# A change to a kernel

A Trainium2 kernel in raw Bass for eight cores. Each change is traced through the code before it is run; then its result is given, and at the end why.

## The reference

~~~python
import math
import jax, jax.numpy as jnp
from jax import lax
import numpy as np
D_MODEL = 2048
BATCH = 1
SEQ = 16384
DEPTH = 1
DEC_BATCH = 4
DEC_SEQ = 2048
PAST_LEN = 128
ATTN_WIDTH = D_MODEL // 2
HEAD_DIM = 64
N_HEADS = ATTN_WIDTH // HEAD_DIM
POOL_WIDTH = D_MODEL - ATTN_WIDTH
POOL_WINDOWS = (2, 4, 8, 16)
N_POOL_GROUPS = len(POOL_WINDOWS)
POOL_GROUP = POOL_WIDTH // N_POOL_GROUPS
DILATED_PATTERNS = ((128, 1), (512, 4), (2048, 16))
D_FF = 4 * D_MODEL
IN_WIDTH = 3 * ATTN_WIDTH + POOL_WIDTH
EPS = 1e-6
NEG = -1e30
kernel_name = "hybrid_dilated_attn_multiscale_pool_encoder"
def _rmsnorm(x, g):
    xf = x.astype(jnp.float32)
    y = xf * lax.rsqrt(jnp.mean(xf * xf, axis=-1, keepdims=True) + EPS)
    return (y * g.astype(jnp.float32)).astype(x.dtype)
def _alibi_slopes(n_heads):
    return jnp.asarray([2.0 ** (-8.0 * (h + 1) / n_heads) for h in range(n_heads)], dtype=jnp.float32)
def _block_size(L, r):
    bs = 1
    while bs * 2 <= r and L % (bs * 2) == 0:
        bs *= 2
    return bs
def _dilated_branch(q, k, v, slopes, window, dilation):
    B, T, H, Dh = q.shape
    d = dilation
    r = window // (2 * d)
    L = T // d
    bs = _block_size(L, r)
    nb = -(-r // bs)
    nblk = L // bs
    Kw = (2 * nb + 1) * bs
    pad = nb * bs
    def split(a):
        return a.reshape(B, L, d, H, Dh).transpose(0, 2, 3, 1, 4)
    qb = split(q).astype(jnp.float32).reshape(B, d, H, nblk, bs, Dh)
    kp = jnp.pad(split(k), ((0, 0), (0, 0), (0, 0), (pad, pad), (0, 0)))
    vp = jnp.pad(split(v), ((0, 0), (0, 0), (0, 0), (pad, pad), (0, 0)))
    idx = jnp.arange(nblk)[:, None] * bs + jnp.arange(Kw)[None, :]
    kw = kp[:, :, :, idx, :].astype(jnp.float32)
    vw = vp[:, :, :, idx, :].astype(jnp.float32)
    s = jnp.einsum('bchnqe,bchnke->bchnqk', qb, kw)
    qpos = jnp.arange(nblk)[:, None] * bs + jnp.arange(bs)[None, :]
    kpos = idx - pad
    dist = jnp.abs(qpos[:, :, None] - kpos[:, None, :])
    valid = (dist <= r) & (kpos[:, None, :] >= 0) & (kpos[:, None, :] < L)
    bias = -slopes[:, None, None, None] * (dist * d).astype(jnp.float32)[None]
    s = jnp.where(valid[None, None, None], s + bias[None, None], NEG)
    m = jnp.max(s, axis=-1, keepdims=True)
    p = jnp.exp(s - m)
    den = jnp.sum(p, axis=-1, keepdims=True)
    o = jnp.einsum('bchnqk,bchnke->bchnqe', p, vw) / den
    lse = (m + jnp.log(den))[..., 0]
    o = o.reshape(B, d, H, L, Dh).transpose(0, 3, 1, 2, 4).reshape(B, T, H, Dh)
    lse = lse.reshape(B, d, H, L).transpose(0, 3, 1, 2).reshape(B, T, H)
    return o, lse
def _dilated_attention(q, k, v):
    slopes = _alibi_slopes(q.shape[2])
    outs, lses = [], []
    for window, dil in DILATED_PATTERNS:
        o, lse = _dilated_branch(q, k, v, slopes, window, dil)
        outs.append(o)
        lses.append(lse)
    w = jax.nn.softmax(jnp.stack(lses, axis=0), axis=0)
    out = jnp.sum(w[..., None] * jnp.stack(outs, axis=0), axis=0)
    return out.astype(q.dtype)
def _multiscale_pool(u, pool_w, pool_scale):
    B, T, C = u.shape
    uf = u.astype(jnp.float32)
    cs = jnp.concatenate([jnp.zeros((B, 1, C), jnp.float32), jnp.cumsum(uf, axis=1)], axis=1)
    ug = uf.reshape(B, T, N_POOL_GROUPS, POOL_GROUP)
    csg = cs.reshape(B, T + 1, N_POOL_GROUPS, POOL_GROUP)
    t = jnp.arange(T)
    outs = []
    for g, w in enumerate(POOL_WINDOWS):
        lo = jnp.clip(t - w // 2, 0, T)
        hi = jnp.clip(t + w // 2, 0, T)
        ssum = csg[:, hi, g, :] - csg[:, lo, g, :]
        cnt = (hi - lo).astype(jnp.float32)[None, :, None]
        outs.append(ssum / cnt - ug[:, :, g, :])
    pooled = jnp.stack(outs, axis=2)
    y = jnp.einsum('btgc,gcd->btgd', pooled, pool_w.astype(jnp.float32)).reshape(B, T, C)
    return (y * pool_scale.astype(jnp.float32)).astype(u.dtype)
def _layer(x, ln1_g, w_in, pool_w, pool_scale, w_out, ln2_g, w1, w2):
    B, T, _ = x.shape
    h = _rmsnorm(x, ln1_g)
    proj = h @ w_in
    q = proj[..., :ATTN_WIDTH].reshape(B, T, N_HEADS, HEAD_DIM) * (HEAD_DIM ** -0.5)
    k = proj[..., ATTN_WIDTH:2 * ATTN_WIDTH].reshape(B, T, N_HEADS, HEAD_DIM)
    v = proj[..., 2 * ATTN_WIDTH:3 * ATTN_WIDTH].reshape(B, T, N_HEADS, HEAD_DIM)
    u = proj[..., 3 * ATTN_WIDTH:]
    attn = _dilated_attention(q, k, v).reshape(B, T, ATTN_WIDTH)
    pool = _multiscale_pool(u, pool_w, pool_scale)
    x = x + jnp.concatenate([attn, pool], axis=-1) @ w_out
    h = _rmsnorm(x, ln2_g)
    x = x + jnp.square(jax.nn.relu(h @ w1)) @ w2
    return x
def _trunk(x, ln1_g, w_in, pool_w, pool_scale, w_out, ln2_g, w1, w2, final_g):
    for l in range(DEPTH):
        x = _layer(x, ln1_g[l], w_in[l], pool_w[l], pool_scale[l], w_out[l], ln2_g[l], w1[l], w2[l])
    return _rmsnorm(x, final_g)
def setup_inputs(seed: int = 0) -> dict:
    key = jax.random.key(seed)
    ks = jax.random.split(key, 11)
    f32 = jnp.float32
    x_prompt = jax.random.normal(ks[0], (BATCH, SEQ, D_MODEL), f32)
    x_sample = jax.random.normal(ks[1], (DEC_BATCH, DEC_SEQ, D_MODEL), f32)
    ln1_g = 1.0 + 0.02 * jax.random.normal(ks[2], (DEPTH, D_MODEL), f32)
    w_in = jax.random.normal(ks[3], (DEPTH, D_MODEL, IN_WIDTH), f32) * D_MODEL ** -0.5
    pool_w = jax.random.normal(ks[4], (DEPTH, N_POOL_GROUPS, POOL_GROUP, POOL_GROUP), f32) * POOL_GROUP ** -0.5
    pool_scale = 1.0 + 0.1 * jax.random.normal(ks[5], (DEPTH, POOL_WIDTH), f32)
    w_out = jax.random.normal(ks[6], (DEPTH, D_MODEL, D_MODEL), f32) * D_MODEL ** -0.5
    ln2_g = 1.0 + 0.02 * jax.random.normal(ks[7], (DEPTH, D_MODEL), f32)
    w1 = jax.random.normal(ks[8], (DEPTH, D_MODEL, D_FF), f32) * D_MODEL ** -0.5
    w2 = jax.random.normal(ks[9], (DEPTH, D_FF, D_MODEL), f32) * D_FF ** -0.5
    final_g = 1.0 + 0.02 * jax.random.normal(ks[10], (D_MODEL,), f32)
    return {"x_prompt": x_prompt, "x_sample": x_sample, "ln1_g": ln1_g, "w_in": w_in,
            "pool_w": pool_w, "pool_scale": pool_scale, "w_out": w_out, "ln2_g": ln2_g,
            "w1": w1, "w2": w2, "final_g": final_g}
def reference(x_prompt, x_sample, ln1_g, w_in, pool_w, pool_scale, w_out, ln2_g, w1, w2, final_g):
    y_prompt = _trunk(x_prompt, ln1_g, w_in, pool_w, pool_scale, w_out, ln2_g, w1, w2, final_g)
    y_sample = _trunk(x_sample, ln1_g, w_in, pool_w, pool_scale, w_out, ln2_g, w1, w2, final_g)
    return (y_prompt, y_sample)
~~~

## The kernel

This version passes the check below. Parts that the changes do not touch are left out, as marked.

~~~python
import contextlib
import numpy as np
import concourse.bass as bass
import concourse.mybir as mybir
from concourse.bass_utils import run_bass_kernel_spmd
F32 = mybir.dt.float32
BF16 = mybir.dt.bfloat16
U8 = mybir.dt.uint8
AF = mybir.ActivationFunctionType
ALU = mybir.AluOpType
D = 2048
DFF = 8192
EPS = 1e-6
NCORES = 8
NROW = 5120
NOWN = 3072
VW = 1536
ENGS = ("pe", "act", "dve", "pool", "sp")
EPOCH = 16000
KB = 1024
FAR = 60000.0
class Op:
    __slots__ = ("eng", "fn", "dma", "waits", "marked", "sem", "val", "semkey", "seq", "clk",
                 "idx", "prio", "burst", "need", "users", "missing", "ready", "start", "end")
    def __init__(self, eng, fn, dma, semkey):
        self.eng, self.fn, self.dma, self.semkey = eng, fn, dma, semkey
        self.waits = []
        self.marked = False
        self.sem = None
        self.val = 0
        self.seq = 0
        self.clk = None
        self.need = set()
        self.users = []
def free_size(ap):
    n = 1
    for _, k in list(ap.ap)[1:]:
        n *= k
    return n
class Cost:
    def __init__(self, eng):
        self.eng = eng
        self.ns = 0.0
        self.land = 0.0
    def _vec(self, out, ins):
        n = free_size(out)
        if self.eng == "pool":
            self.ns = 100.0 + 2.25 * n
            return
        psum = any(x.tensor.name == "ps" for x in ins)
        half = all(_DTSIZE[x.dtype] == 2 for x in [out, *ins]) and not psum
        dims = max(len(list(x.ap)) for x in [out, *ins])
        per = 0.53 if half and dims < 5 else (1.7 if dims > 3 and psum else 1.06)
        self.ns = 150.0 + per * n
    def matmul(self, out, lhsT, rhs, start, stop, skip_group_check):
        n = free_size(rhs)
        self.ns = max(64.0, n / 2.4 + 3.0) * (4.2 if _DTSIZE[rhs.dtype] == 4 else 1.0)
    def activation(self, out, in_, func, scale=1.0):
        self.ns = 190.0 + 0.83 * free_size(out) + (0.0 if isinstance(scale, float) else 90.0)
    def tensor_tensor(self, out, in0, in1, op):
        self._vec(out, [in0, in1])
    def scalar_tensor_tensor(self, out, in0, scalar, in1, op0, op1):
        self._vec(out, [in0, in1])
    def tensor_scalar(self, out, in0, scalar1, scalar2, op0, op1=None):
        self._vec(out, [in0])
    def tensor_copy(self, out, in_):
        self._vec(out, [in_])
    def tensor_reduce(self, out, in_, op, axis):
        self._vec(in_, [in_])
    def memset(self, ap, value):
        self.ns = 150.0 + free_size(ap)
    def dma_start(self, out, in_):
        n = 1
        for _, k in list(in_.ap):
            n *= k
        run = list(out.ap)[-1][1] * _DTSIZE[out.dtype]
        self.land = n * max(_DTSIZE[in_.dtype], _DTSIZE[out.dtype]) / 300.0 * (1.4 if run < 512 else 1.0)
        self.ns = 700.0 if self.eng == "pool" else 400.0
class Sched:
    MARGIN = {"pe": 230.0, "act": 160.0, "dve": 150.0, "pool": 150.0}
    def __init__(self, nc):
        self.nc = nc
        self.ops = []
        self.last_w = {}
        self.readers = {}
        self.range = {}
        self.alias = None
        self.last_dma = {}
        self.urgent = False
        self.burst = None
    def reg(self, key, off, nbytes, p0=0, p1=128):
        assert self.alias is None and key not in self.range, key
        self.range[key] = (off, off + nbytes, p0, p1)
    def freeze(self):
        self.alias = {}
        items = list(self.range.items())
        for k, (a, b, p, q) in items:
            self.alias[k] = tuple(k2 for k2, (a2, b2, p2, q2) in items
                                  if k2 != k and a < b2 and a2 < b and p < q2 and p2 < q)
    def op(self, eng, fn, reads=(), writes=(), dma=False, semkey=None):
# ... lines 101 to 121 left out
        for r in reads:
            self.readers.setdefault(r, []).append(o)
        for r in writes:
            self.last_w[r] = o
            self.readers[r] = []
        self.ops.append(o)
        return o
    def pe(self, fn, reads=(), writes=()):
        return self.op("pe", fn, reads, writes)
    def act(self, fn, reads=(), writes=()):
        return self.op("act", fn, reads, writes)
    def dve(self, fn, reads=(), writes=()):
        return self.op("dve", fn, reads, writes)
    def evict(self, eng, fn, reads, writes):
        o = self.op(eng, fn, reads, writes)
        o.prio = (0, o.idx)
    def pool(self, fn, reads=(), writes=()):
        return self.op("pool", fn, reads, writes)
    def dma(self, eng, out, in_, reads=(), writes=(), semkey=None):
        if semkey is None:
            semkey = writes[0]
        return self.op(eng, lambda e: e.dma_start(out=out, in_=in_), reads, writes,
                       dma=True, semkey=semkey)
    def plan(self):
        cost = {e: Cost(e) for e in ENGS}
        for o in self.ops:
            o.missing = len(o.need)
            o.ready = 0.0
            for d in o.need:
                d.users.append(o)
        open_ = {e: [] for e in ENGS}
        for o in self.ops:
            if o.missing == 0:
                open_[o.eng].append(o)
        free = {e: 0.0 for e in ENGS}
        wire = 0.0
# ... lines 158 to 161 left out
        while True:
# ... lines 163 to 186 left out
            stale.add(e)
            order.append(o)
            for u in o.users:
                if u.eng == e and not o.dma:
# ... lines 191 to 199 left out
                if u.missing == 0:
                    open_[u.eng].append(u)
                    stale.add(u.eng)
        assert len(order) == len(self.ops)
        self.ops = order
    def place_waits(self):
        count = {}
        known_of = {e: {} for e in ENGS}
        for o in self.ops:
            eng = o.eng
            clockkey = ("dma", o.semkey) if o.dma else eng
            count[clockkey] = o.seq = count.get(clockkey, 0) + 1
            known = known_of[eng]
            best = {}
            for d in o.need:
                if d.eng == "pe" and eng == "pe" and not d.dma:
                    continue
                dk = ("dma", d.semkey) if d.dma else d.eng
                if known.get(dk, 0) < d.seq and (dk not in best or best[dk].seq < d.seq):
                    best[dk] = d
            keep = [(dk, d) for dk, d in best.items()
                    if not any(d2 is not d and d2.clk.get(dk, 0) >= d.seq for d2 in best.values())]
            for dk, d in keep:
                d.marked = True
                o.waits.append(d)
                for k, v in d.clk.items():
                    if known.get(k, 0) < v:
                        known[k] = v
                if known.get(dk, 0) < d.seq:
                    known[dk] = d.seq
            o.clk = dict(known)
            o.clk[clockkey] = max(o.clk.get(clockkey, 0), o.seq)
    def emit(self):
        nc = self.nc
# ... lines 234 to 237 left out
        def get_sem(key):
            if key not in sems:
                sems[key] = stack.enter_context(nc.semaphore("s%d" % len(sems)))
            return sems[key]
# ... lines 242 to 255 left out
        for o in self.ops:
            per[o.eng].append(o)
        def run(name, eng):
            for o in per[name]:
                for d in o.waits:
                    eng.wait_ge(d.sem, d.val)
                ins = o.fn(eng)
                if o.marked:
                    ins.then_inc(o.sem, 16 if o.dma else 1)
            if name == "sp":
                for o in final.values():
                    eng.wait_ge(o.sem, o.val)
        with nc.Block() as block:
            @block.tensor
            def _(e):
                run("pe", e)
            @block.scalar
            def _(e):
                run("act", e)
            @block.vector
            def _(e):
                run("dve", e)
            @block.gpsimd
            def _(e):
                run("pool", e)
            @block.sync
            def _(e):
                run("sp", e)
        stack.close()
_DTSIZE = {F32: 4, BF16: 2}
def class_of(r):
    return 4 * (r % 4) + r // 4
def build_program():
    nc = bass.Bass("TRN2", target_bir_lowering=False)
    def din(name, shape, dt=F32):
        return nc.dram_tensor(name, list(shape), dt, kind="ExternalInput").ap()
    xT = din("xT", [10 * 128, 16 * 512]).rearrange("(b p) (k t) -> b p k t", p=128, t=512)
    xh_d = din("xh", [128, 16 * 48])
    wk_d = din("wk", [8 * 128, 2048])
    wq_d = din("wq", [8 * 128, 2048])
    wu_d = din("wu", [8 * 128, 2048])
    wv_d = din("wv", [2 * 128, 16 * 512])
    wo_d = din("wo", [16 * 128, 2048])
    w1_d = din("w1", [64 * 128, 2048])
    w2_d = din("w2", [64 * 128, 2048])
    pw_d = din("pw", [128, 4 * 2 * 256])
    cols_d = din("cols", [128, 64])
    base_d = din("base", [3 * 128, 1216])
    er_d = din("er", [128, 3 * 4 * 16])
    yT = nc.dram_tensor("yT", [3 * 128, 16 * 1024], F32, kind="ExternalOutput").ap()
    yT = yT.rearrange("(u p) (m t) -> u p m t", p=128, t=1024)
    def scratch(name, shape, dt):
        return nc.dram_tensor(name, list(shape), dt).ap()
    KT = scratch("KT", [1024, NROW], BF16)
    VA = scratch("VA", [NROW, VW], BF16)
    QT = scratch("QT", [3 * 1024, 1024], BF16)
    HT = scratch("HT", [3 * 128, 16 * 1024], BF16).rearrange("(u p) (k t) -> u p k t", p=128, t=1024)
    AO = scratch("AO", [3 * 128, 8 * 1024], BF16).rearrange("(u p) (k t) -> u p k t", p=128, t=1024)
    R1 = scratch("R1", [128, NOWN], F32)
    S = Sched(nc)
    stack = contextlib.ExitStack()
    ARENA = 203 * KB
    arena = stack.enter_context(nc.sbuf_tensor("arena", [128, ARENA], U8))
    ones = stack.enter_context(nc.sbuf_tensor("ones", [128, 128], F32))
    cols = stack.enter_context(nc.sbuf_tensor("cols_sb", [128, 64], F32))
    er = stack.enter_context(nc.sbuf_tensor("er_sb", [128, 3 * 4 * 16], F32))
    hTh = stack.enter_context(nc.sbuf_tensor("hTh", [128, 16 * 48], BF16))
    uh = stack.enter_context(nc.sbuf_tensor("uh", [128, 8 * 48], F32))
    rsh = stack.enter_context(nc.sbuf_tensor("rsh", [128, 48], F32))
    rcol = [stack.enter_context(nc.sbuf_tensor("rcol%d" % i, [128, 4], F32)) for i in range(2)]
    ps = stack.enter_context(nc.psum_tensor("ps", [128, 4096], F32))
    g1c, g2c, gfc, psc = cols[:, 0:16], cols[:, 16:32], cols[:, 32:48], cols[:, 48:56]
    def tile(key, off, shape, dt, p0=0, p1=128):
        n = _DTSIZE[dt]
        for s in shape:
            n *= s
        assert off % 4 == 0 and off + n <= ARENA, (key, off, n)
        if key is not None:
            S.reg(key, off, n, p0, p1)
        a = arena[:, off:off + n].bitcast(dt)
        if len(shape) == 2:
            a = a.rearrange("p (a b) -> p a b", b=shape[1])
        elif len(shape) == 3:
            a = a.rearrange("p (a b c) -> p a b c", b=shape[1], c=shape[2])
        return a
    def bank(b):
        return ps[:, 512 * b:512 * b + 512]
    bank_rr = [0]
    bank_set = [list(range(8))]
    def next_bank():
        bank_rr[0] += 1
        return bank_set[0][bank_rr[0] % len(bank_set[0])]
    wk = [tile(("wk", m), 4 * KB * m, [16, 128], BF16) for m in range(8)]
    wv = []
    for n in range(2):
        for h in range(2):
            S.reg(("wv", n, h), 32 * KB + 16 * KB * n + 8 * KB * h, 8 * KB)
        wv.append(tile(None, 32 * KB + 16 * KB * n, [16, 512], BF16))
    wq = [tile(("wq", m), 64 * KB + 4 * KB * m, [16, 128], BF16) for m in range(8)]
    hT = []
    for i in range(2):
        for k in range(16):
            S.reg(("hT", i, k), 96 * KB + 16 * KB * i + KB * k, KB)
        hT.append(tile(None, 96 * KB + 16 * KB * i, [16, 512], BF16))
    NXS = 3
    xs = [tile(("xs", i), 128 * KB + 8 * KB * i, [4, 512], F32) for i in range(NXS)]
    sq = [tile(("sq", i), 152 * KB + 4 * KB * i, [1024], F32) for i in range(2)]
    acc = tile("acc", 160 * KB, [1024], F32)
    acc2 = acc[:, 0:512]
    rsB = [tile(("rsB", i), 166 * KB + 2 * KB * i, [512], F32) for i in range(2)]
    stk = [tile(("stk", i), 170 * KB + 4 * KB * i, [4, 512], BF16) for i in range(2)]
    stq = []
    for m in range(8):
        S.reg(("stq", m), 178 * KB + 2 * KB * m, 2 * KB)
    stq = tile(None, 178 * KB, [8, 1024], BF16)
    stv = [tile(("stv", i), 194 * KB + 3 * KB * i, [8, 192], BF16) for i in range(2)]
    xhs = tile("xhs", 200 * KB, [16, 48], F32)
    x0q = tile("x0q", 178 * KB, [4, 512], F32)
    xk = tile(None, 0, [16, 1024], BF16)
    h2 = xk
    for k in range(16):
        S.reg(("xk", k), 2 * KB * k, 2 * KB)
    yq = []
    for q in range(4):
        off = 32 * KB + 16 * KB * q
        for k in range(4):
            for j in range(4):
                S.reg(("y", 4 * q + k, j), off + 4 * KB * k + KB * j, KB)
        yq.append(tile(None, off, [4, 1024], F32))
    def y_ap(m, t0, n):
        return yq[m // 4][:, m % 4, t0:t0 + n]
    def y_res(m, t0, n):
        return [("y", m, j) for j in range(t0 // 256, (t0 + n) // 256)]
    NWR = 8
    wr = [tile(("wr", i), 96 * KB + 4 * KB * i, [16, 128], BF16) for i in range(NWR)]
    NW1, NW2 = 4, 6
    w1r = [tile(("w1r", i), 96 * KB + 4 * KB * i, [16, 128], BF16) for i in range(NW1)]
    w2r = [tile(("w2r", i), ((112 + 4 * i) if i < 4 else (144 + 4 * (i - 4))) * KB, [2048], BF16)
           for i in range(NW2)]
    w2x = [tile(("w2r", 6 + i), (168 + 4 * i) * KB, [2048], BF16) for i in range(2)]
    def w2_slot(n):
        l = n % 64
        i = l % NW2 if l < 60 else (6, 7, 0, 1)[l - 60]
        return i, (w2r + w2x)[i]
    at = tile(None, 128 * KB, [8, 1024], BF16)
    po = []
    for k in range(8):
        S.reg(("at", k), (128 + 2 * k) * KB, 2 * KB)
        po.append(tile(("po", k), ((144 + 2 * k) if k < 4 else (190 + 2 * (k - 4))) * KB, [1024], BF16))
    aT = []
    for i in range(2):
        for f in range(4):
            for h in range(2):
                S.reg(("aT", i, f, h), 128 * KB + 8 * KB * i + 2 * KB * f + KB * h, KB)
        aT.append(tile(None, 128 * KB + 8 * KB * i, [4, 1024], BF16))
    rl = [tile(("rl", i), 152 * KB + 2 * KB * i, [512], F32) for i in range(2)]
    frs = tile(None, 152 * KB, [1024], F32)
    r2b = tile(None, 156 * KB, [1024], F32)
    for h in range(2):
        S.reg(("r2b", h), 156 * KB + 2 * KB * h, 2 * KB)
    fsq = [tile(("fsq", i), 160 * KB + 2 * KB * i, [512], F32) for i in range(2)]
    facc = tile(None, 164 * KB, [1024], F32)
    for j in range(4):
        S.reg(("facc", j), 164 * KB + KB * j, KB)
        S.reg(("frs", j), 152 * KB + KB * j, KB)
    NXR = 3
    xr = []
    for i in range(NXR):
        for h in range(2):
            S.reg(("xr", i, h), (160 + 4 * i + 2 * h) * KB, 2 * KB)
        xr.append(tile(None, (160 + 4 * i) * KB, [1024], F32))
    osq = [tile(("osq", i), (172 + 4 * i) * KB, [1024], F32) for i in range(2)]
    oacc = tile("oacc", 180 * KB, [1024], F32)
    pw = tile("pw", 199 * KB, [4, 2, 256], BF16)
    UTW = 1040
    pools = []
    for tag, o in ((0, 32 * KB), (1, 160 * KB)):
        b_ = {"tag": tag}
        b_["ut"] = [tile(("ut", tag, i), o + 4160 * i, [UTW], F32) for i in range(2)]; o += 8320
        b_["sa"] = tile(("sa", tag), o, [UTW], F32); o += 4160
        b_["sb"] = tile(("sb", tag), o, [UTW], F32); o += 4160
        b_["pooled"] = []
        for i in range(2):
            for k in range(2):
                S.reg(("pooled", tag, i, k), o + 2 * KB * k, 2 * KB)
            b_["pooled"].append(tile(None, o, [2, 1024], BF16)); o += 4 * KB
        b_["r1b"] = tile(("r1b", tag), o, [1024], F32); o += 4 * KB
        assert o <= (64 if tag == 0 else 190) * KB, o
        pools.append(b_)
    def att_bufs(tag, place, nq, npt):
        b_ = {"tag": tag, "n": 0}
        def many(name, n, shape, dt, size):
            return [tile((name, tag, i), place[name] + size * i, shape, dt) for i in range(n)]
        b_["qt"] = many("qt", nq, [1024], BF16, 2 * KB)
        b_["kt"] = many("kt", nq, [3072], BF16, 6 * KB)
        for name, n in (("va1", 9), ("va16a", 16), ("va16b", 8)):
            b_[name] = tile((name, tag), place[name], [n, 192], BF16)
        for c in range(4):
            S.reg(("va4", tag, c), place["va4"] + 3 * 384 * c, 3 * 384)
        b_["va4"] = tile(None, place["va4"], [4, 3, 192], BF16)
        b_["tb1"] = tile(("tb1", tag), place["tb1"], [2, 512], BF16)
        b_["tb4"] = tile(("tb4", tag), place["tb4"], [2, 512], BF16)
        b_["tb16"] = tile(("tb16", tag), place["tb16"], [2, 192], BF16)
        b_["base"] = tile(("base", tag), place["base"], [1216], F32)
        b_["pt"] = many("pt", npt, [1024], BF16, 2 * KB)
        S.reg(("rc", tag, 0), place["rc"], 4 * KB, 64, 128)
        S.reg(("rc", tag, 1), place["rc"], 4 * KB, 0, 64)
        b_["rc"] = tile(None, place["rc"], [1024], F32)
        if "ao" in place:
            S.reg(("ao", tag, 0), place["ao"], 2 * KB, 0, 64)
            S.reg(("ao", tag, 1), place["ao"], 2 * KB, 64, 128)
            b_["ao"] = tile(None, place["ao"], [1024], BF16)
        return b_
    o = 64 * KB
    early_at = {"qt": o, "va16a": o + 4 * KB, "va4": o + 10 * KB, "va1": o + 10 * KB + 4608,
                "tb1": o + 10 * KB + 8064, "tb16": o + 12 * KB + 8064, "base": o + 12 * KB + 8832,
                "pt": o + 12 * KB + 13696, "ao": o + 16 * KB + 13696,
                "kt": 178 * KB, "rc": 190 * KB, "va16b": 200 * KB, "tb4": 164 * KB}
    assert early_at["ao"] + 2 * KB <= 96 * KB
    att0 = att_bufs(0, early_at, 2, 2)
    o = 160 * KB
    late_at = {"qt": o, "kt": o + 2 * KB, "va16a": o + 8 * KB, "va16b": o + 8 * KB, "va1": o + 14 * KB,
               "va4": o + 14 * KB, "tb1": o + 14 * KB + 4608, "tb4": o + 16 * KB + 4608,
               "tb16": o + 18 * KB + 4608, "base": o + 18 * KB + 4608 + 768,
               "pt": o + 18 * KB + 4608 + 768 + 4864}
    late_at["rc"] = late_at["pt"] + 4 * KB
    late_at["ao"] = late_at["rc"] + 4 * KB
    assert late_at["ao"] + 2 * KB <= 199 * KB, late_at["ao"]
    att1 = att_bufs(1, late_at, 1, 2)
    S.freeze()
    S.pool(lambda e: e.memset(ones[:], 1.0), writes=["ones"])
    S.dma("sp", cols[:], cols_d, writes=["cols"])
    def mm(out, lhsT, rhs, start, stop, reads, writes):
        S.pe(lambda e: e.matmul(out, lhsT=lhsT, rhs=rhs, start=start, stop=stop,
                                skip_group_check=True), reads, writes)
    def rsqrt_of(dst, src, reads, keys):
        S.dve(lambda e: e.tensor_scalar(out=dst, in0=src, scalar1=1.0 / D, scalar2=EPS,
                                        op0=ALU.mult, op1=ALU.add), reads=reads, writes=keys)
        S.act(lambda e: e.activation(out=dst, in_=dst, func=AF.Ln), reads=keys, writes=keys)
        S.act(lambda e: e.activation(out=dst, in_=dst, func=AF.Exp, scale=-0.5),
              reads=keys, writes=keys)
    KT_r = KT.rearrange("(m p) t -> p m t", p=128)
    QT_r = QT.rearrange("(u m p) t -> u p m t", p=128, m=8)
    BLOCKS = (2, 3, 4, 5, 6, 7, 0, 1, 8, 9)
    B0, B1 = BLOCKS[:2]
    def x_buf(b, q):
        i = (4 * b + q) % NXS
        return (x0q, "x0q") if (b, q) == (B0, 3) else (xs[i], ("xs", i))
    def load_x(b, q, after=()):
        xt, key = x_buf(b, q)
        S.dma("sp", xt, xT[b][:, 4 * q:4 * q + 4, :], reads=after, writes=[key])
    def prep(b, q):
        xt, xkey = x_buf(b, q)
        sl = b % 2
        xf = xt.rearrange("p a b -> p (a b)")
        for hf in range(2):
            idx = 2 * q + hf
            S.act(lambda e, hf=hf, idx=idx: e.activation(
                out=sq[idx % 2], in_=xf[:, 1024 * hf:1024 * hf + 1024], func=AF.Square),
                reads=[xkey], writes=[("sq", idx % 2)])
            if idx == 1:
                S.pool(lambda e: e.tensor_tensor(out=acc, in0=sq[0], in1=sq[1], op=ALU.add),
                       reads=[("sq", 0), ("sq", 1)], writes=["acc"])
            elif idx > 1:
                S.pool(lambda e, idx=idx: e.tensor_tensor(out=acc, in0=acc, in1=sq[idx % 2], op=ALU.add),
                       reads=["acc", ("sq", idx % 2)], writes=["acc"])
        for kk in range(4):
            kc = 4 * q + kk
            S.dve(lambda e, kk=kk, kc=kc: e.tensor_scalar(
                out=hT[sl][:, kc, :], in0=xt[:, kk, :], scalar1=g1c[:, kc:kc + 1], scalar2=None,
                op0=ALU.mult), reads=[xkey, "cols"], writes=[("hT", sl, kc)])
        if q == 3:
            S.pool(lambda e: e.tensor_tensor(out=acc2, in0=acc[:, 0:512], in1=acc[:, 512:1024], op=ALU.add),
                   reads=["acc"], writes=["acc"])
            if 2 <= b < 8:
                u, hf = (b - 2) // 2, b % 2
                S.dma("sp", HT[u][:, :, 512 * hf:512 * hf + 512], hT[sl],
                      reads=[("hT", sl, k) for k in range(16)], writes=[("HT", u, hf)],
                      semkey=("HTst", sl))
    def stats(b):
        sl = b % 2
        pb = next_bank()
        mm(bank(pb), ones[:], acc2, True, True, ["ones", "acc"], [("ps", pb)])
        rsqrt_of(rsB[sl], bank(pb), [("ps", pb)], [("rsB", sl)])
        pc = next_bank()
        for j in range(4):
            mm(ps[:, 512 * pc + j:512 * pc + j + 1], acc2[:, 128 * j:128 * j + 128], ones[:, 0:1],
               j == 0, True, ["ones", "acc"], [("ps", pc)])
        rsqrt_of(rcol[sl][:], ps[:, 512 * pc:512 * pc + 4], [("ps", pc)], [("rcol", sl)])
        if 2 <= b < 8:
            S.dma("sp", R1[:, 512 * (b - 2):512 * (b - 2) + 512], rsB[sl],
                  reads=[("rsB", sl)], writes=[("R1", b - 2)], semkey=("R1st", sl))
    def k_chunk(b, m):
        sl = b % 2
        pb = next_bank()
        for kc in range(16):
            mm(bank(pb), wk[m][:, kc, :], hT[sl][:, kc, :], kc == 0, kc == 15,
               [("hT", sl, kc), ("wk", m)], [("ps", pb)])
        g = m // 4
        def out():
            S.evict("dve", lambda e: e.tensor_tensor(out=stk[g][:, m % 4, :], in0=bank(pb), in1=rsB[sl], op=ALU.mult),
                  reads=[("ps", pb), ("rsB", sl)], writes=[("stk", g)])
            if m % 4 == 3:
                S.dma("sp", KT_r[:, 4 * g:4 * g + 4, 512 * b:512 * b + 512], stk[g],
                      reads=[("stk", g)], writes=[("KT", b, g)], semkey=("stkst", g))
        return out
    def q_chunk(b, m):
        sl = b % 2
        u, hf = (b - 2) // 2, b % 2
        pb = next_bank()
        for kc in range(16):
            mm(bank(pb), wq[m][:, kc, :], hT[sl][:, kc, :], kc == 0, kc == 15,
               [("hT", sl, kc), ("wq", m)], [("ps", pb)])
        dst = stq[:, m, :].rearrange("p (a b j) -> p a b j", a=4, b=4)[:, :, :, 32 * hf:32 * hf + 32]
        src = bank(pb).rearrange("p (j b a) -> p a b j", a=4, b=4)
        rsp = rsB[sl].rearrange("p (j b a) -> p a b j", a=4, b=4)
        S.evict("dve", lambda e: e.tensor_tensor(out=dst, in0=src, in1=rsp, op=ALU.mult),
              reads=[("ps", pb), ("rsB", sl)], writes=[("stq", m)])
        if hf == 1 and m == 7:
            S.dma("sp", QT_r[u], stq, reads=[("stq", k) for k in range(8)], writes=[("QT", u)],
                  semkey="stqst")
    def v_chunk(b, j, n):
        sl = b % 2
        pb = next_bank()
        i = (4 * b + j) % 2
        for kc in range(16):
            mm(bank(pb), hT[sl][:, kc, 128 * j:128 * j + 128], wv[n][:, kc, :], kc == 0, kc == 15,
               [("hT", sl, kc), ("wv", n, kc // 8)], [("ps", pb)])
        dst = stv[i][:, 4 * n:4 * n + 4, :].rearrange("p a (b c) -> p a b c", c=64)[:, :, 0:3:2, :]
        src = bank(pb).rearrange("p (a b c) -> p a b c", b=2, c=64)
        S.evict("act", lambda e: e.activation(out=dst, in_=src, func=AF.Copy, scale=rcol[sl][:, j:j + 1]),
              reads=[("ps", pb), ("rcol", sl)], writes=[("stv", i)])
        if n == 1:
            r0 = 512 * b + 128 * j
            S.dma("sp", VA[r0:r0 + 128, :], stv[i].rearrange("p a b -> p (a b)"),
                  reads=[("stv", i)], writes=[("VA", b, j)], semkey=("stvst", i))
    def load_slice(dst, key, src, m, after=()):
        S.dma("pool", dst.rearrange("p a b -> p (a b)") if len(dst.shape) == 3 else dst,
              src[128 * m:128 * m + 128, :], reads=after, writes=[key])
    landed = [x_buf(B0, 3)[1]]
    for q in range(4):
        load_x(B0, q)
    for m in range(8):
        load_slice(wk[m], ("wk", m), wk_d, m, landed if m > 0 else [])
    for m in range(8):
        load_slice(wq[m], ("wq", m), wq_d, m, landed)
    for n in range(2):
        for h in range(2):
            S.dma("pool", wv[n][:, 8 * h:8 * h + 8, :].rearrange("p a b -> p (a b)"),
                  wv_d[128 * n:128 * n + 128, 4096 * h:4096 * h + 4096], reads=landed, writes=[("wv", n, h)])
    for i in range(2):
        S.dve(lambda e, i=i: e.memset(stv[i][:, :, 64:128], 1.0), writes=[("stv", i)])
    for q in range(4):
        prep(B0, q)
    def load_rest():
        landed = [x_buf(B1, 3)[1]]
        S.dma("sp", er[:], er_d, reads=landed, writes=["er"])
        S.dma("sp", xhs.rearrange("p a b -> p (a b)"), xh_d, reads=landed, writes=["xhs"])
    def halo_prep():
        xf = xhs.rearrange("p a b -> p (a b)")
        for kc in range(16):
            S.dve(lambda e, kc=kc: e.tensor_scalar(
                out=hTh[:, 48 * kc:48 * kc + 48], in0=xhs[:, kc, :], scalar1=g1c[:, kc:kc + 1],
                scalar2=None, op0=ALU.mult), reads=["xhs", "cols"], writes=["hTh"])
        S.act(lambda e: e.activation(out=sq[0][:, 0:768], in_=xf, func=AF.Square),
              reads=["xhs"], writes=[("sq", 0)])
        S.dve(lambda e: e.tensor_reduce(out=sq[1][:, 0:48],
                                        in_=sq[0][:, 0:768].rearrange("p (k t) -> p t k", t=48),
                                        op=ALU.add, axis=mybir.AxisListType.X),
              reads=[("sq", 0)], writes=[("sq", 1)])
        pb = next_bank()
        mm(ps[:, 512 * pb:512 * pb + 48], ones[:], sq[1][:, 0:48], True, True, ["ones", ("sq", 1)],
           [("ps", pb)])
        rsqrt_of(rsh[:], ps[:, 512 * pb:512 * pb + 48], [("ps", pb)], ["rsh"])
    seq = []
    first = {}
    for b in BLOCKS:
        first[b] = len(seq)
        for m in range(8):
            seq.append((b, lambda b=b, m=m: k_chunk(b, m)))
        if 2 <= b < 8:
            for m in range(8):
                seq.append((b, lambda b=b, m=m: q_chunk(b, m)))
        for j in range(4):
            for n in range(2):
                seq.append((b, lambda b=b, j=j, n=n: v_chunk(b, j, n)))
    side = {}
    side.setdefault(0, []).append(lambda: stats(B0))
    for b0, b in zip(BLOCKS, BLOCKS[1:]):
        p0 = first[b0]
        for q in range(4):
            side.setdefault(p0 + 1 + q, []).append(
                lambda b=b, q=q: (load_x(b, q, [("wv", 1, 1)] if b == B1 else []), prep(b, q)))
        if b == B1:
            side.setdefault(p0 + 4, []).append(load_rest)
        side.setdefault(p0 + 12, []).append(lambda b=b: stats(b))
    side.setdefault(first[5] + 10, []).append(halo_prep)
    def load_hx(u):
        for q in range(4):
            S.dma("sp", xk[:, 4 * q:4 * q + 4, :], HT[u][:, 4 * q:4 * q + 4, :],
                  reads=[("HT", u, 0), ("HT", u, 1)], writes=[("xk", 4 * q + k) for k in range(4)],
                  semkey=("xk", q))
    UNITS = (1, 0, 2)
    def load_r1(u):
        tag = 0 if u == UNITS[0] else 1
        S.dma("sp", pools[tag]["r1b"], R1[:, 1024 * u:1024 * u + 1024],
              reads=[("R1", 2 * u), ("R1", 2 * u + 1)], writes=[("r1b", tag)])
    wr_n = [0]
    wr_list = [w for u in range(3) for w in [(wu_d, m) for m in range(8)] + [(wo_d, m) for m in range(16)]]
    def wr_load(n, end):
        if n < end:
            src, m = wr_list[n]
            load_slice(wr[n % NWR], ("wr", n % NWR), src, m)
    def wr_next():
        n = wr_n[0]
        wr_n[0] += 1
        return n
    def slice_chunk(n, rhs, hf):
        pb = next_bank()
        for kc in range(16):
            ap, key = rhs(kc)
            mm(bank(pb), wr[n % NWR][:, kc, :], ap[:, 512 * hf:512 * hf + 512], kc == 0, kc == 15,
               [key, ("wr", n % NWR)], [("ps", pb)])
        return pb
    def wr_start(pos):
        for n in range(24 * pos, 24 * pos + NWR):
            wr_load(n, len(wr_list))
    def u_job(u):
        tag = 0 if u == UNITS[0] else 1
        pos = UNITS.index(u)
        B = pools[tag]
        sa, sb = B["sa"], B["sb"]
        def rhs(kc):
            return xk[:, kc, :], ("xk", kc)
        for m in range(8):
            n = wr_next()
            g = m // 2
            w = 2 << g
            us = m % 2
            if pos == 0:
                pb = next_bank()
                for kc in range(16):
                    mm(ps[:, 512 * pb:512 * pb + 48], wr[n % NWR][:, kc, :], hTh[:, 48 * kc:48 * kc + 48],
                       kc == 0, kc == 15, ["hTh", ("wr", n % NWR)], [("ps", pb)])
                S.dve(lambda e, pb=pb, m=m: e.tensor_tensor(
                    out=uh[:, 48 * m:48 * m + 48], in0=ps[:, 512 * pb:512 * pb + 48], in1=rsh[:], op=ALU.mult),
                    reads=[("ps", pb), "rsh"], writes=["uh"])
            for hf in range(2):
                pb = slice_chunk(n, rhs, hf)
                S.evict("dve", lambda e, pb=pb, us=us, hf=hf: e.tensor_tensor(
                    out=B["ut"][us][:, 8 + 512 * hf:520 + 512 * hf], in0=bank(pb),
                    in1=B["r1b"][:, 512 * hf:512 * hf + 512], op=ALU.mult),
                    reads=[("ps", pb), ("r1b", tag)], writes=[("ut", tag, us)])
            wr_load(n + NWR, 24 * pos + 24)
            for side_, c0 in ((0, 0), (1, 1032)):
                S.dve(lambda e, us=us, m=m, side_=side_, c0=c0: e.tensor_copy(
                    out=B["ut"][us][:, c0:c0 + 8],
                    in_=uh[:, 48 * m + 16 * u + 8 * side_:48 * m + 16 * u + 8 * side_ + 8]),
                    reads=["uh"], writes=[("ut", tag, us)])
            uu = B["ut"][us]
            S.dve(lambda e, uu=uu: e.tensor_tensor(out=sa[:, 1:1040], in0=uu[:, 0:1039], in1=uu[:, 1:1040],
                                                   op=ALU.add), reads=[("ut", tag, us)], writes=[("sa", tag)])
            cur, oth, cn, on = sa, sb, ("sa", tag), ("sb", tag)
            lo, hi, sh = 1, 1040, 1
            for lvl in range(g):
                nlo, nhi = lo + sh, hi - sh
                S.dve(lambda e, cur=cur, oth=oth, nlo=nlo, nhi=nhi, sh=sh: e.tensor_tensor(
                    out=oth[:, nlo:nhi], in0=cur[:, nlo - sh:nhi - sh], in1=cur[:, nlo + sh:nhi + sh],
                    op=ALU.add), reads=[cn], writes=[on])
                cur, oth, cn, on = oth, cur, on, cn
                lo, hi = nlo, nhi
                sh *= 2
            e0 = (4 * u + g) * 16
            for c0, ec in ((8, e0), (1024, e0 + 8)):
                S.dve(lambda e, cur=cur, c0=c0, ec=ec: e.tensor_tensor(
                    out=cur[:, c0:c0 + 8], in0=cur[:, c0:c0 + 8], in1=er[:, ec:ec + 8], op=ALU.mult),
                    reads=[cn, "er"], writes=[cn])
            S.dve(lambda e, cur=cur, uu=uu, m=m, w=w, g=g: e.scalar_tensor_tensor(
                out=B["pooled"][g % 2][:, m % 2, :], in0=cur[:, 8:1032], scalar=1.0 / w, in1=uu[:, 8:1032],
                op0=ALU.mult, op1=ALU.subtract),
                reads=[cn, ("ut", tag, us)], writes=[("pooled", tag, g % 2, m % 2)])
            if m % 2 == 1:
                for dtl in range(2):
                    mo = 2 * g + dtl
                    for hf in range(2):
                        pb = next_bank()
                        for cc in range(2):
                            mm(bank(pb), pw[:, g, cc, 128 * dtl:128 * dtl + 128],
                               B["pooled"][g % 2][:, cc, 512 * hf:512 * hf + 512], cc == 0, cc == 1,
                               ["pw", ("pooled", tag, g % 2, cc)], [("ps", pb)])
                        S.act(lambda e, pb=pb, hf=hf, mo=mo: e.activation(
                            out=po[mo][:, 512 * hf:512 * hf + 512], in_=bank(pb), func=AF.Copy,
                            scale=psc[:, mo:mo + 1]), reads=[("ps", pb), "cols"], writes=[("po", mo)])
    def load_xr(u, m):
        i = (16 * u + m) % NXR
        S.dma("sp", xr[i].rearrange("p (b t) -> p b t", t=512),
              xT[2 + 2 * u:4 + 2 * u, :, m, :].rearrange("b p t -> p b t"),
              writes=[("xr", i, 0), ("xr", i, 1)], semkey=("xr", i))
    def o_job(u):
        pos = UNITS.index(u)
        def rhs(kc):
            return (at[:, kc, :], ("at", kc)) if kc < 8 else (po[kc - 8], ("po", kc - 8))
        for m in range(2):
            load_xr(u, m)
        for m in range(16):
            n = wr_next()
            i = (16 * u + m) % NXR
# ... lines 763 to 788 left out
    def load_qk(B, u, hp):
        tag, i = B["tag"], (8 * u + hp) % len(B["qt"])
        S.dma("sp", B["qt"][i], QT[1024 * u + 128 * hp:1024 * u + 128 * hp + 128, :],
              reads=[("QT", u)], writes=[("qt", tag, i)])
        S.dma("sp", B["kt"][i], KT[128 * hp:128 * hp + 128, 1024 * u:1024 * u + 3072],
              reads=[("KT", b, hp // 4) for b in range(2 * u, 2 * u + 6)], writes=[("kt", tag, i)])
    def vsrc(hp, row0, pat):
        return bass.AP(VA.tensor, VA.offset + row0 * VW + hp * 192, pat)
    def va_reads(u):
        return [("VA", b, j) for b in range(2 * u, 2 * u + 6) for j in range(4)]
# ... lines 799 to 814 left out
    def load_base(B, u):
        S.dma("sp", B["base"], base_d[128 * u:128 * u + 128, :], writes=[("base", B["tag"])])
    slopes = [2.0 ** (-8.0 * (h + 1) / 16) for h in range(16)]
    def gen_tab(B, kind, hp):
        name, b0, n = {0: ("tb1", 0, 512), 2: ("tb4", 512, 512), 3: ("tb16", 1024, 192)}[kind]
        for h in range(2):
            S.act(lambda e, h=h, sc=-slopes[2 * hp + h]: e.activation(
                out=B[name][:, h, :], in_=B["base"][:, b0:b0 + n], func=AF.Exp, scale=sc),
                reads=[("base", B["tag"])], writes=[(name, B["tag"])])
    ACC = (2, 4)
    def acc_ap(h, c0, n):
        return ps[:, 512 * ACC[h] + c0:512 * ACC[h] + c0 + n]
    def bc(ap, reps):
        a = [list(x) for x in ap.ap]
        return bass.AP(ap.tensor, ap.offset, a[:-1] + [[0, reps]] + a[-1:])
    def pair16(p8):
        r = 4 * (p8 % 4) + p8 // 4
        return slice(r, r + 3, 2)
# ... lines 833 to 837 left out
        def put(c0, n, keys, qsel):
            for h in range(2):
                p = slice(64 * h, 64 * h + 64)
                mm(ps[:, 512 * h + c0:512 * h + c0 + n], k_[p, keys], qg[(p, *qsel)], c0 == 0, True,
                   [("qt", tag, i), ("kt", tag, i)], [("ps", h)])
# ... lines 843 to 884 left out
        def view(t):
            return t.rearrange("p (h a c) -> p h a c", h=2, c=n) if n else t
# ... lines 887 to 892 left out
        def put(h, out, c0, v, rhs, vres):
            bk = ACC[h] + c0 // 512
            st = bk not in opened
            opened.add(bk)
            mm(out, v[:, 64 * h:64 * h + 128], rhs, st, True, [("pt", tag, pi), vres], [("ps", bk)])
# ... lines 898 to 951 left out
    BRANCH = ((0, (0, 1, 2, 3)), (1, (8, 9)), (2, (4, 5, 6, 7)), (3, (10, 11)))
    def head_pair(B, u, hp):
# ... lines 954 to 982 left out
        norm(B, u, hp)
    for i, (b, fn) in enumerate(seq):
        bank_set[0] = list(range(8)) if 2 <= b < 8 else [6, 7]
        evict = fn()
        if i > 0 and evict is not None:
            evict()
        for f in side.get(i, ()):
            f()
        if i == 0:
# ... lines 992 to 1003 left out
    def load_w1(n, end):
        if n < end:
            load_slice(w1r[n % NW1], ("w1r", n % NW1), w1_d, n % 64)
    def load_w2(n):
        i, dst = w2_slot(n)
        load_slice(dst, ("w2r", i), w2_d, n % 64)
    def load_at(u):
        for q in range(2):
            S.dma("sp", at[:, 4 * q:4 * q + 4, :], AO[u][:, 4 * q:4 * q + 4, :],
                  reads=[("AO", u, 4 * q + k) for k in range(4)],
                  writes=[("at", 4 * q + k) for k in range(4)], semkey=("at", q))
# ... lines 1015 to 1031 left out
    def ffn_y(u, gs, m, t0, nt):
        pb = next_bank()
        out = ps[:, 512 * pb:512 * pb + nt]
        todo = [(g, fc) for g in gs for fc in range(4)]
        for k, (g, fc) in enumerate(todo):
            n = 64 * u + 4 * g + fc
            i2, w2_ = w2_slot(n)
            mm(out, w2_[:, 128 * m:128 * m + 128], aT[g % 2][:, fc, t0:t0 + nt],
               k == 0, k == len(todo) - 1, [("aT", g % 2, fc, t0 // 512), ("w2r", i2)], [("ps", pb)])
        ya, yr = y_ap(m, t0, nt), y_res(m, t0, nt)
        S.evict("dve", lambda e: e.tensor_tensor(out=ya, in0=out, in1=ya, op=ALU.add),
              reads=[("ps", pb), *yr], writes=yr)
# ... lines 1044 to 1056 left out
    def fin_stats(t0, nt):
        pb = next_bank()
        out = ps[:, 512 * pb:512 * pb + nt]
        js = range(t0 // 256, (t0 + nt) // 256)
        mm(out, ones[:], facc[:, t0:t0 + nt], True, True, ["ones"] + [("facc", j) for j in js], [("ps", pb)])
        rsqrt_of(frs[:, t0:t0 + nt], out, [("ps", pb)], [("frs", j) for j in js])
    def fin_out(u, q, t0, nt):
        js = range(t0 // 256, (t0 + nt) // 256)
        for m in range(4 * q, 4 * q + 4):
            ya, yr = y_ap(m, t0, nt), y_res(m, t0, nt)
            S.dve(lambda e, m=m, ya=ya: e.scalar_tensor_tensor(
                out=ya, in0=ya, scalar=gfc[:, m:m + 1], in1=frs[:, t0:t0 + nt], op0=ALU.mult, op1=ALU.mult),
                reads=[*yr, "cols"] + [("frs", j) for j in js], writes=yr)
        S.dma("sp", yT[u][:, 4 * q:4 * q + 4, t0:t0 + nt], yq[q][:, :, t0:t0 + nt],
              reads=[r for m in range(4 * q, 4 * q + 4) for r in y_res(m, t0, nt)],
              writes=[("out", u, q, t0)], semkey=("yst", q, t0))
    NG = 16
    def a_group(u, g):
        for fc in range(4):
            for hf in range(2):
                ffn_a(u, g, fc, hf)
    def used_w2(u, g):
        for l in range(4 * g + NW2, 4 * g + NW2 + (6 if g == NG - 3 else 4)):
            load_w2(64 * u + l)
# ... lines 1081 to 1131 left out
    def put(diff, d, dead):
        return np.where((np.abs(diff) <= 64) & ~dead, np.abs(diff) * d, FAR)
# ... lines 1134 to 1149 left out
def _edges(pos, T):
    out = np.zeros((4, 16), dtype=np.float32)
    p = np.concatenate([pos[:8], pos[-8:]])
    for g, w in enumerate((2, 4, 8, 16)):
        lo = np.clip(p - w // 2, 0, T)
        hi = np.clip(p + w // 2, 0, T)
        out[g] = w / (hi - lo).astype(np.float32)
    return out
_NC_CACHE = {}
def kernel(x_prompt, x_sample, ln1_g, w_in, pool_w, pool_scale, w_out, ln2_g, w1, w2, final_g):
# ... lines 1160 to 1167 left out
    def slices(w):
        n = w.shape[1] // 128
        return f(w.reshape(16, 128, n, 128).transpose(2, 1, 0, 3)).reshape(n * 128, 2048)
    cols = np.zeros((128, 64), dtype=np.float32)
    cols[:, 0:16], cols[:, 16:32], cols[:, 32:48] = col(ln1_g), col(ln2_g), col(final_g)
    cols[:, 48:56] = col(pool_scale)
    wv = w_in[:, 2048:3072].reshape(16, 128, 2, 512).transpose(2, 1, 0, 3)
    common = {
        "wq": slices(w_in[:, 0:1024]), "wk": slices(w_in[:, 1024:2048]),
        "wv": f(wv).reshape(256, 8192), "wu": slices(w_in[:, 3072:4096]),
        "wo": slices(f(w_out).reshape(D, D)), "w1": slices(f(w1).reshape(D, DFF)),
        "w2": f(w2).reshape(DFF, D),
# ... lines 1180 to 1190 left out
    for c in range(NCORES):
        own = [3 * c + u for u in range(3)]
        rows = [line[b] if 0 <= b < len(line) else zero for b in range(3 * c - 1, 3 * c + 4)]
        x = np.concatenate(rows, axis=0)
        xT = f(x.reshape(10, 512, 16, 128).transpose(0, 3, 2, 1)).reshape(1280, 8192)
        xh = np.zeros((3, 2, 8, D), dtype=np.float32)
        bases, edges = [], np.zeros((3, 4, 16), dtype=np.float32)
        for u, b in enumerate(own):
            _, i, n = where[b]
            ml, mr = i > 0, i < n - 1
            bases.append(_base(ml, mr))
            edges[u] = _edges(np.arange(1024 * i, 1024 * i + 1024), 1024 * n)
            if ml:
# ... lines 1204 to 1210 left out
        m["er"] = f(np.broadcast_to(edges.reshape(1, 192), (128, 192)))
        in_maps.append(m)
    res = run_bass_kernel_spmd(nc, in_maps, core_ids=list(range(NCORES)))
    y_prompt = np.zeros_like(x_prompt)
# ... lines 1215 to 1226 left out
~~~

## The check

Each version is built for the chip and then run in the instruction-level simulator with its race detector on. The run must end, and the outputs must be finite and agree with the reference within bounds. A version can fail by a data race, a semaphore race, a deadlock, NaN or inf, wrong values, a read of memory that it has not written, or a refusal by the build. The simulator fills memory that was never written with NaN and refuses most reads of bytes that still belong to an earlier tile.

## Change 1, to the kernel above

~~~diff
--- before.py
+++ after.py
@@ -368,7 +368,7 @@
     for m in range(8):
         S.reg(("stq", m), 178 * KB + 2 * KB * m, 2 * KB)
     stq = tile(None, 178 * KB, [8, 1024], BF16)
-    stv = [tile(("stv", i), 194 * KB + 3 * KB * i, [8, 192], BF16) for i in range(2)]
+    stv = [tile(("stv", i), 194 * KB + 3 * KB * i, [8, 192], BF16) for i in range(3)]
     xhs = tile("xhs", 200 * KB, [16, 48], F32)
     x0q = tile("x0q", 178 * KB, [4, 512], F32)
     xk = tile(None, 0, [16, 1024], BF16)
@@ -577,7 +577,7 @@
     def v_chunk(b, j, n):
         sl = b % 2
         pb = next_bank()
-        i = (4 * b + j) % 2
+        i = j % 3 if b == B0 else (4 * b + j) % 2
         for kc in range(16):
             mm(bank(pb), hT[sl][:, kc, 128 * j:128 * j + 128], wv[n][:, kc, :], kc == 0, kc == 15,
                [("hT", sl, kc), ("wv", n, kc // 8)], [("ps", pb)])
@@ -603,12 +603,12 @@
         for h in range(2):
             S.dma("pool", wv[n][:, 8 * h:8 * h + 8, :].rearrange("p a b -> p (a b)"),
                   wv_d[128 * n:128 * n + 128, 4096 * h:4096 * h + 4096], reads=landed, writes=[("wv", n, h)])
-    for i in range(2):
+    for i in range(3):
         S.dve(lambda e, i=i: e.memset(stv[i][:, :, 64:128], 1.0), writes=[("stv", i)])
     for q in range(4):
         prep(B0, q)
     def load_rest():
-        landed = [x_buf(B1, 3)[1]]
+        landed = [("wv", 1, 1)]
         S.dma("sp", er[:], er_d, reads=landed, writes=["er"])
         S.dma("sp", xhs.rearrange("p a b -> p (a b)"), xh_d, reads=landed, writes=["xhs"])
     def halo_prep():
@@ -636,9 +636,11 @@
         if 2 <= b < 8:
             for m in range(8):
                 seq.append((b, lambda b=b, m=m: q_chunk(b, m)))
-        for j in range(4):
+        rows = ((0, 1, 2), (3,)) if b == B0 else ((0,), (1,), (2,), (3,))
+        for js in rows:
             for n in range(2):
-                seq.append((b, lambda b=b, j=j, n=n: v_chunk(b, j, n)))
+                for j in js:
+                    seq.append((b, lambda b=b, j=j, n=n: v_chunk(b, j, n)))
     side = {}
     side.setdefault(0, []).append(lambda: stats(B0))
     for b0, b in zip(BLOCKS, BLOCKS[1:]):
@@ -646,9 +648,8 @@
         for q in range(4):
             side.setdefault(p0 + 1 + q, []).append(
                 lambda b=b, q=q: (load_x(b, q, [("wv", 1, 1)] if b == B1 else []), prep(b, q)))
-        if b == B1:
-            side.setdefault(p0 + 4, []).append(load_rest)
         side.setdefault(p0 + 12, []).append(lambda b=b: stats(b))
+    side.setdefault(first[4], []).append(load_rest)
     side.setdefault(first[5] + 10, []).append(halo_prep)
     def load_hx(u):
         for q in range(4):
~~~

### Trace

1. The hunks, in order.
 - `stv` grows from two to three tiles. The new one is ("stv", 2), at 194 + 6 = 200 KB, `[8, 192]` BF16.
 - `v_chunk` takes its slot from `j % 3` in block B0 = 2, and from the old expression elsewhere. This touches ("stv", i) and the semkey ("stvst", i).
 - The memset of the ones columns also covers slot 2. `load_rest` gates its two DMAs on ("wv", 1, 1) in place of the last B1 x buffer.
 - The V chunks of block 2 go in order n=0: j 0,1,2; n=1: j 0,1,2; then j=3, n 0,1.
 - `load_rest` moves from `p0 + 4` = 4 to `first[4]`.

2. Does the new tile fit? One tile is 8·192·2 = 3072 bytes. 200 KB is 204800, and the end is 207872. `ARENA = 203 * KB` is 207872, so `off + n <= ARENA` holds with equality. The offset divides by 4. The arena itself does not grow.

3. Which tiles share bytes 204800 to 207872? `xhs` has 16·48·4 = 3072 bytes at 200 KB, an exact overlap. `pw` has 4·2·256·2 = 4096 bytes at 199 KB, so it covers 199 to 203 KB. Early `va16b` has 8·192·2 = 3072 bytes at 200 KB. `stq` ends at 194 KB, `x0q` at 186 KB, early `rc` at 194 KB, and `po` at 198 KB. ("stv", 1) ends at exactly 200 KB. The new key is registered by `tile` before `S.freeze()`, whose test `a < b2 and a2 < b and p < q2 and p2 < q` pairs it with `xhs`, `pw` and `va16b`. The body of `op` that applies `alias` is left out.

4. Could the `xhs` load overwrite V data waiting in slot 2? Each block among 2 to 7 has 8 + 8 + 8 entries, and the regrouped block 2 still has 3·2 + 1·2 = 8 V entries. Thus `first[3]` = 24, `first[4]` = 48, `first[5]` = 72. Slot 2 is used at entries 18 (n=0, j=2) and 21 (n=1, j=2). `load_rest` is recorded after entry 48, so the slot's users precede it in program order: the memset, two evictions, and the store with `reads=[("stv", i)]`. The `xhs` DMA carries `writes=["xhs"]`, and the alias relation of step 3 makes the store one of its predecessors. At the old place, entry 4, the load would have come before those users and its data would have been overwritten before `halo_prep`. The move removes that order.

5. Does anything write these bytes between the memset and entry 21? The memset is recorded before `prep(B0, q)`. `xhs` has one load, now after 48. Early `va16b` and `pw` loads are in left-out code. `pw` also covers `xhs`, which `halo_prep` reads at entry 82, and `va16b` belongs to attention, which needs K and V rows for `range(2 * u, 2 * u + 6)`, many of them made after block 2. Nothing printed intrudes on the ones columns.

6. Are all bytes of the slot 2 store written? The DVE memset covers columns 64 to 127 of all 8 groups. Eviction n writes groups 4n to 4n+3, and `[:, :, 0:3:2, :]` takes columns 0 to 63 and 128 to 191. Both n cover the 8 groups, so 192 columns in each are defined. The evictions write SBUF BF16 outputs from PSUM F32 input on ScalarE, which may read PSUM.

7. Does grouping mix the halves of a slot? Entries 16, 17, 18 evict n=0 to slots 0, 1, 2. Entries 19, 20, 21 evict n=1 to slots 0, 1, 2, each followed by `VA[r0:r0 + 128, :]` with r0 = 1024, 1152, 1280. Entry 22 has j=3, slot 3 % 3 = 0, n=0; its write must follow the slot 0 store of entry 19, through `readers`. Entry 23 completes it and stores at row 1408. Block 3 then has i = (12 + j) % 2 = 0, 1, 0, 1. Its first write to slot 0 follows the j=3 store, and its write to slot 1 follows that of entry 20. Block 9, the last, uses (36 + j) % 2, again slots 0 and 1 only. No slot is refilled between its halves.

8. Can the stores' semaphore counts blend? The Trainium skill's DMA page warns that two DMAs in flight on one semaphore can satisfy a wait early. ("stvst", 0) is incremented by the entry 19 store and then by the entry 23 store. The latter needs the entry 22 eviction, which itself waited for the first store to finish, so they are never in flight together. ("stvst", 2) has one store in the whole program. `er` and `xhs` have one load each on their own keys.

9. Are the PSUM banks disturbed? Each V chunk calls `next_bank()` once, as before, over eight banks in block 2. Only the pairing with (j, n) changes. Each chunk opens with `kc == 0` and closes with its eviction on ("ps", pb), and the bank's next first matmul writes that key, hence waits for the ScalarE read. The lambda binds `b=b, j=j, n=n`, so late binding of `j` does not occur. `rcol[sl][:, j:j + 1]` still follows j.

10. What did the old gate supply? It ordered `er` and `xhs` behind the x load into `xs[0]` ((12+3)%3 = 0), which holds no data they consume. The new gate names the last `wv` load, recorded on the pool queue before any chunk. `er` is first read in `u_job`, and `xhs` in `halo_prep` at 82, both after 48 and both by named reads. As extra readers of ("wv", 1, 1), the DMAs only hold later writers of 56 to 64 KB.

11. Can the later DMA block the sync queue for ever? `plan` appends an operation only when its needs are placed and asserts that all were placed; its selection lines are partly left out. Each engine runs a subsequence of that list, so waits point backwards: the `xhs` load waits for a store earlier on the same queue, whose eviction needs matmuls, `rcol` and the earlier writes of slot 2. `assert len(order) == len(self.ops)` rules out a cycle in the needs.

12. Do side positions collide? Entry 48 holds `load_rest` alone; x loads for block 5 begin at 49, stats at 60. `halo_prep` at 82 remains after its load. The new key adds one semaphore; a rough tally of the printed keys is well under the 256 that the skill's overview states.

13. Weighing: no fault was found. The riskiest access is the `xhs` DMA into bytes that the j=2 store reads. `S.reg` and the overlap test in `freeze`, together with the recording after entry 48, order it. What remains is the unprinted alias loop in `op` and the placement of the `va16b` and `pw` loads. The forecast is a pass.

Verdict before the run: it passes the check (chance of passing: 91 in 100).

### Result

The version passed the check. It also gave the right result on a Trainium2 chip.

## Why change 1 passed

A near version produced NaN or inf:

~~~text
NonfiniteError: arena has 103 nan elements, 0.052388509114583336%
~~~

From that version to this one:

~~~diff
--- before.py
+++ after.py
@@ -609,5 +609,5 @@
         prep(B0, q)
     def load_rest():
-        landed = [x_buf(B1, 3)[1]]
+        landed = [("wv", 1, 1)]
         S.dma("sp", er[:], er_d, reads=landed, writes=["er"])
         S.dma("sp", xhs.rearrange("p a b -> p (a b)"), xh_d, reads=landed, writes=["xhs"])
@@ -649,7 +649,6 @@
             side.setdefault(p0 + 1 + q, []).append(
                 lambda b=b, q=q: (load_x(b, q, [("wv", 1, 1)] if b == B1 else []), prep(b, q)))
-        if b == B1:
-            side.setdefault(p0 + 4, []).append(load_rest)
         side.setdefault(p0 + 12, []).append(lambda b=b: stats(b))
+    side.setdefault(first[4], []).append(load_rest)
     side.setdefault(first[5] + 10, []).append(halo_prep)
     def load_hx(u):
~~~

The third V staging tile takes 200 to 203 KB, exactly the bytes of `xhs`. Its columns 64 to 127 hold ones written once by the memset; no eviction rewrites them. The weak point is a halo load between that memset and the slot's only store. `side.setdefault(first[4], []).append(load_rest)` records the load after entry 48, whereas slot 2 is last used at entry 21. `S.reg` plus `freeze` make the two keys aliases, so the load waits for the store (the alias loop in `op` is left out).

In the near version `load_rest` ran at `p0 + 4`, entry 4: after the memset, before the evictions of entries 18 and 21. FP32 halo bytes replaced the ones and went out as BF16. The message fits: 103 / 0.00052388509 is 196608 = 128 · 1536, the size of one `stv` tile read by its store. It names no instruction, so that store is likely, not stated. The V evictions would also have spoiled `xhs` before `halo_prep`; not run that far.

The deciding rule comes from the code: overlapping keys are ordered by recording order, which prevents a race but does not keep contents alive. The kernel before the change had two `stv` tiles, ending at 200 KB, so its early load touched neither.

The trace in hindsight. The forecast was right. Steps 3 to 5 decided it: exact overlap with `xhs`, slot 2 used at entries 18 and 21, load after 48, nothing printed writing the ones columns in between. Step 4 has one false clause: it counts the memset among the slot's users and says that at the old place the load would have come before those users, whereas the memset is recorded before `prep(B0, q)` and so before entry 4. It therefore tells only half of what the old place would do: it names the lost halo data, while the run stopped on NaN that fits the lost ones columns, which step 5 guards by its question. The clause does not touch the order in the changed version. Steps 3, 5 and 11 rested partly on left-out lines: the alias loop in `op`, the `va16b` and `pw` loads, and the choice in `plan`. The pass, in the simulator and on the chip, settles those doubts for this program.

To carry over. When a new buffer slot shares bytes with another tile and part of it is filled only once, list every write to those bytes between that fill and the slot's last read. Alias tracking orders such a write but does not preserve the filled columns.
